# A change to a kernel

A Trainium2 kernel in raw Bass. Each change is traced through the code before it is run; then its result is given, and at the end why.

## The inputs

From the reference program:

~~~python
D_MODEL = 1024
BATCH = 1
SEQ = 256
DEPTH = 2
HEAD_DIM = 64
N_HEADS = D_MODEL // HEAD_DIM
MIX_WIDTH = N_HEADS * HEAD_DIM
N_MIXERS = 3
Q_BLOCK = 128
ROPE_THETA = 10000.0
EPS = 1e-6
NEG_INF = -1e30
BIG = 1e30
SCALE = HEAD_DIM ** -0.5
NSA_KV_HEADS = 4
NSA_CMP_LEN = 32
NSA_CMP_STRIDE = 16
NSA_SLC_LEN = 64
NSA_TOPK = 16
NSA_WINDOW = 512
NSA_Q_BLOCK = 64
A_IN = MIX_WIDTH + 6 * NSA_KV_HEADS * HEAD_DIM + 3 * N_HEADS + MIX_WIDTH
SWA_KV_HEADS = 2
SWA_WINDOW = 128
B_IN = MIX_WIDTH + 2 * SWA_KV_HEADS * HEAD_DIM + MIX_WIDTH
C_IN = 3 * MIX_WIDTH + N_HEADS + MIX_WIDTH
DEPTH_2 = 1
CHUNK = 64
N_META = 16
QBLK = 128
SB_HEADS = 8
SB_HEAD_DIM = D_MODEL // SB_HEADS
DF_HEADS = 8
DF_HEAD_DIM = D_MODEL // (2 * DF_HEADS)
SB_W = SB_HEADS * SB_HEAD_DIM
DF_QK_W = DF_HEADS * 2 * DF_HEAD_DIM
DF_V_W = DF_HEADS * 2 * DF_HEAD_DIM
IN_W = 3 * SB_W + 2 * DF_QK_W + DF_V_W
D_FF = -(-(8 * D_MODEL) // (3 * 256)) * 256
_drawn_inputs = setup_inputs
def setup_inputs(seed=0):
    out = dict(first_inputs(seed))
    for name, value in second_inputs(seed + 1).items():
        if name != "x":
            out[name + "_2"] = value
    return out
def setup_inputs(seed=0):
    import zlib
    import numpy as np
    out = dict(_drawn_inputs(seed))
    spreads = {}
    factors = {'norm_gains': 6.056,
     'a_q_gain': 8.0,
     'a_k_gain': 8.0,
     'a_cmp_pos': 3.177,
     'b_q_gain': 8.0,
     'b_k_gain': 8.0,
     'b_sinks': 64.0,
     'b_gate_2': 22.488,
     'lam_q1_2': 24.248,
     'subln_g_2': 71.064,
     'meta_2': 8.0,
     'norm_mix_g_2': 8.0,
     'w_gate_2': 4.451,
     'lam_k1_2': 7.657,
     'lam_q2_2': 8.0,
     'lam_k2_2': 8.0,
     'w_br_sb_2': 5.866,
     'norm_ffn_g_2': 8.0,
     'w_ffn_gate_2': 3.647,
     'w_ffn_up_2': 3.422,
     'w_ffn_down_2': 3.42}
    for name, (base, spread) in spreads.items():
        noise = np.random.default_rng([zlib.crc32(name.encode()), seed]).standard_normal(out[name].shape)
        drawn = base * np.exp(spread * noise) if base else spread * noise
        out[name] = jnp.asarray(drawn.astype(out[name].dtype))
    for name, factor in factors.items():
        out[name] = (out[name] * factor).astype(out[name].dtype)
    return out
~~~

## The kernel

This version passes the check below. Parts that the changes do not touch are left out, as marked.

~~~python
from contextlib import ExitStack
import numpy as np
import concourse.bass as bass
from concourse import mybir
F = mybir.dt.float32
R = mybir.dt.float32r
B16 = mybir.dt.bfloat16
I32 = mybir.dt.int32
ACT = mybir.ActivationFunctionType
ALU = mybir.AluOpType
X = mybir.AxisListType.X
P = 128
D = 1024
T = 256
KT = D // P
HD = 64
NH = 16
EPS = 1e-6
# ... lines 19 to 25 left out
RING = 4
SLOT = 1024
COL = (0, P + MP)
W_H = 2 * P + MP + P
KEYS = 2 * P + MP
C_ID, C_CB, C_CM, C_BM, C_IF, C_SM, C_END = 0, 128, 160, 192, 200, 232, 360
# ... lines 32 to 37 left out
    for tt in range(2):
# ... lines 39 to 59 left out
    first = {}
# ... lines 61 to 115 left out
def program(nc, io, out):
    chunks, first, NSUB = weight_plan(io)
    sub_of = []
    for n, (view, a, b, subs, how, s0) in enumerate(chunks):
        for j in range(subs):
            sub_of.append((n, j))
    with ExitStack() as ctx:
        def sb(name, shape, dt=F):
# ... lines 124 to 127 left out
        h_hi = sb("h_hi", [P, KT, W_H], R)
        h_lo = sb("h_lo", [P, KT, W_H], R)
        o1_hi = sb("o1_hi", [P, KT, T], R)
        o1_lo = sb("o1_lo", [P, KT, T], R)
        o2 = sb("o2", [P, 2, KT, T], R)
        o2_hi, o2_lo = o2[:, 0], o2[:, 1]
        ar = sb("ar", [P, 14848])
        xres = sb("xres", [P, 2, D])
        xn = sb("xn", [P, 2 * D])
        tmp = sb("tmp", [P, 1792])
# ... lines 138 to 140 left out
        id_slope = sb("id_slope", [P, 2, P], R)
        gb = sb("gb", [P, 6, HD])
        gcol = sb("gcol", [P, 56])
        sub_g = sb("sub_g", [P, P])
        small = sb("small", [P, 760])
        ps = [ctx.enter_context(nc.psum_tensor(f"bank{i}", [P, 512], F)) for i in range(8)]
        S = {}
# ... lines 148 to 162 left out
        ident = cst[:, C_ID:C_ID + P]
# ... lines 164 to 196 left out
        odf = ar[:, 4352:6400].rearrange("p (t n) -> p t n", t=2)
        merged = ar[:, 7424:9472].rearrange("p (a n) -> p a n", a=8)
# ... lines 199 to 217 left out
        r0, r1 = sm[:, 506:522], sm[:, 522:538]
# ... lines 219 to 221 left out
        osd = sm[:, 672:720]
# ... lines 223 to 226 left out
        vrep = tmp[0:64, 256:512].rearrange("p (g r c) -> p g r c", g=4, r=4)
        k2 = tmp[0:64, 512:576]
        k2s = tmp[0:64, 576:640]
        kcd = tmp[0:64, 640:768]
        w2 = tmp[0:64, 1536:1664].rearrange("p (k n) -> p k n", k=2)
        gain_row = tmp[:, 0:D]
        rstd_diag = tmp[:, D:D + T].rearrange("p (t n) -> p t n", t=2)
        def rawsub(s):
            n, j = sub_of[s]
            view, a, b, subs, how, s0 = chunks[n]
            t = raw[:, n % RAW, 0:a * b].rearrange("p (a b) -> p a b", a=a)
            if how == "rows":
                return t[:, j * a // subs:(j + 1) * a // subs, :], a // subs, b
            return t[:, :, j * b // subs:(j + 1) * b // subs], a, b // subs
# ... lines 241 to 246 stand in the diff
        block = ctx.enter_context(nc.Block())
        JOBS = (
            [(qt, hs, (0, 1)) for a in range(0, NH, 2) for qt, hs in ((1, (a,)), (1, (a + 1,)), (0, (a, a + 1)))],
# ... lines 250 to 252 left out
        JQ = (6, 3)
# ... lines 254 to 263 left out
        def _(sp):
# ... lines 265 to 270 left out
            def weights(n):
                view, a, b, subs, how, s0 = chunks[n]
# ... lines 273 to 290 left out
            sp.dma_start(sub_g[:, :], io["subln_g"].partition_broadcast(P)[:, 0]).then_inc(S["ld_misc"], 16)
# ... lines 292 to 313 left out
        def _(pe):
# ... lines 315 to 323 left out
            def tm_half(s, j, kt, xh_, xl_, banks, width=512, k_first=0, k_last=KT - 1):
                wh, wl = split(w_hi, s), split(w_lo, s)
                for i, (lh, ll) in enumerate(zip(xh_(kt), xl_(kt))):
                    last = three(ps[banks[i]][:, 0:width], lh, ll, wh[:, j, :], wl[:, j, :], kt == k_first, kt == k_last)
                return last
            def tm_panel(name_s, xh_, xl_, banks, width=512, rows=2):
                for q in range(KT // rows):
                    s = name_s + q
                    weights_ready(s)
                    for j in range(rows):
                        last = tm_half(s, j, rows * q + j, xh_, xl_, banks, width)
                    last.then_inc(S["sub_used"], 1)
# ... lines 336 to 345 left out
            hx = lambda t: lambda kt: [t[:, kt, COL[i]:COL[i] + P] for i in range(2)]
            hxm = lambda t: lambda kt: [t[:, kt, c:c + P] for c in (COL[0], COL[1], KEYS)]
            ox = lambda t: lambda kt: [t[:, kt, P * i:P * i + P] for i in range(2)]
# ... lines 349 to 361 left out
            def first_panel(name_s, xh_, xl_, banks, ready, base):
                for tt in range(2):
                    for q in range(4):
# ... lines 365 to 367 left out
                        if q % 2 == 0:
                            pe.wait_ge(S[ready], base + 2 * tt + q // 2 + 1)
# ... lines 370 to 375 left out
            def head_transposes(e0, base, srcs):
                for e, src in enumerate(srcs, e0):
                    if e >= 4:
                        pe.wait_ge(S["tq_dve"], base + e - 3)
# ... lines 380 to 391 left out
            def attention(phase, z0):
# ... lines 393 to 418 left out
                def pv(j):
                    qt, heads, brs = jobs[j]
                    quad = j // JQ[phase]
                    pe.wait_ge(S["pt_sb"], j0 + j + 1)
                    if j % JQ[phase] == 0 and quad >= 2:
                        pe.wait_ge(S["og_ready"], 4 * phase + quad - 1)
                    i = 0
                    for h in heads:
                        lo, c = 64 * (h % 2), T * (h // 2 % 2) + P * qt
                        g = h // KV[phase]
                        for br in brs:
                            for kt in range(qt + 1):
                                last = mm(ps[6 + quad % 2][lo:lo + 64, c:c + P], vv[br][:, kt, 64 * g:64 * g + 64],
                                          xn[:, 512 * (j % 2) + P * i:512 * (j % 2) + P * i + P],
# ... lines 433 to 435 left out
                for j in range(n + 3):
# ... lines 437 to 439 left out
                        z_tiles(phase, z0, 3 + j, 4 + j)
                    if 2 <= j <= n + 1:
# ... lines 442 to 455 stand in the diff
            pe.wait_ge(S["ld_rows"], 48)
            nc.tensor.transpose(ps[7][:, 0:56], rows_in, ident[0:56, 0:56]).then_inc(S["gcol_ps"], 1)
            tm_panel(first["a_q"] + 4, hx(h_hi), hx(h_lo), (2, 3))
            tm_panel(first["a_c"], hx(h_hi), hx(h_lo), (4, 5))
            pe.wait_ge(S["gcol_sb"], 1)
            tm_panel(first["a_s"], hx(h_hi), hx(h_lo), (6, 7))
            pe.wait_ge(S["rp_free"], 6)
            pe.wait_ge(S["rp_act"], 6)
            tm_panel(first["a_w"], hx(h_hi), hx(h_lo), (4, 5))
            tm_panel(first["a_gl"], hx(h_hi), hx(h_lo), (2, 3), width=48, rows=8)
# ... lines 466 to 495 left out
            nc.tensor.transpose(ps[3][:, 256:320], kcd, ident[0:64, 0:64]).then_inc(S["cm_ps3"], 1)
# ... lines 497 to 506 left out
            for j in range(4):
                last = nc.tensor.transpose(ps[3][:, P * j:P * j + P], pc[:, P * j:P * j + P], ident)
# ... lines 509 to 514 left out
                       pcT.rearrange("p (t h n) -> p t h n", t=2, h=2)[:, :, half, :], start=True, stop=True)
                if f % 2:
                    o.then_inc(S["cm_o"], 1)
# ... lines 518 to 524 stand in the diff
            pe.wait_ge(S["rp_free"], 12)
            tm_panel(first["b_kv"], hx(h_hi), hx(h_lo), (4, 5), width=256, rows=4)
            z_tiles(1, first["b_z"], 0, 2)
# ... lines 528 to 530 left out
            head_transposes(2, 12, q_tiles(1))
            z_tiles(1, first["b_z"], 2, 3)
            head_transposes(4, 12, k_tiles(2, 2))
# ... lines 534 to 540 stand in the diff
            last.then_inc(S["m_ps"], 1)
            pe.wait_ge(S["m_h"], 1)
            norm_transposes(2)
            for f in range(8):
                if f >= 4:
                    pe.wait_ge(S["fm_act"], f - 3)
                fm_tile(first["sq"] + f, hq(h_hi), hq(h_lo), ps[f % 4][:, 0:T], 2 if f == 0 else None)
            for f in range(8):
# ... lines 549 to 552 left out
                fm_tile(first["sk"] + f, hk(h_hi), hk(h_lo), ps[f % 4][:, 0:KEYS])
# ... lines 554 to 575 left out
            for quad in range(2):
                base = 12 * quad
                for hh in range(4):
                    h = 4 * quad + hh
                    b = ps[3 + hh % 2]
                    if hh >= 2:
                        pe.wait_ge(S["zb_sp"], 5 * quad + hh - 1)
# ... lines 583 to 591 left out
                for hh in range(4):
                    pe.wait_ge(S["zb_lo"], 5 * quad + hh + 1)
                    if hh >= 2:
                        pe.wait_ge(S["zb_la"], 5 * quad + hh - 1)
# ... lines 596 to 605 left out
                pe.wait_ge(S["zb_lo"], 5 * quad + 5)
# ... lines 607 to 614 left out
                pe.wait_ge(S["zb_a"], 5 * quad + 5)
                for hh in range(4):
                    h = 4 * quad + hh
                    pe.wait_ge(S["zb_am"], 4 * quad + hh + 1)
                    if hh >= 2:
                        pe.wait_ge(S["zb_olo"], 4 * quad + hh - 1)
# ... lines 621 to 634 left out
            def d_scores(u):
                h, c = u // 2, u % 2
                if c == 0:
                    pe.wait_ge(S["idsl"], h + 1)
# ... lines 639 to 646 left out
                mm(b[:, 160:448], dqT[lo:lo + 64, h, P:T], dkT[lo:lo + 64, h, 0:KEYS], start=False, stop=True).then_inc(S["d_ps"], 1)
            def d_transposes(h):
# ... lines 649 to 655 left out
                nc.tensor.transpose(ps[5][0:MP, P:T], w[:, 288:320], ident).then_inc(S["d_tr"], 1)
            def d_pv(h):
                pe.wait_ge(S["d_wt"], 2 * h + 2)
                if h >= 2:
                    pe.wait_ge(S["d_o"], h - 1)
# ... lines 661 to 677 left out
                    d_pv(h - 2)
            pe.wait_ge(S["gt_t"], 16)
            for f in range(8):
# ... lines 681 to 687 stand in the diff
                        k = 4 * half + j
                        last = nc.tensor.transpose(ps[4 + 2 * tt + half][:, P * j:P * j + P], odf[:, tt, P * k:P * k + P], ident)
                    last.then_inc(S["ot_ps"], 1)
            pe.wait_ge(S["ot_lo"], 12)
            for f in range(8):
                if f < 4:
                    pe.wait_ge(S["y_sb"], f + 5)
# ... lines 695 to 703 stand in the diff
            s = first["ffn"]
            def down(p, s):
                pe.wait_ge(S["f_lo"], p + 1)
# ... lines 707 to 727 left out
        def _(act):
            nxt = [0]
            A = nc.scalar.activation
            def split_hi_to(n):
                while nxt[0] < min(n, NSUB):
                    s = nxt[0]
                    c = sub_of[s][0]
                    act.wait_ge(S[f"raw{c % RAW}"], 16 * (c // RAW + 1))
                    if s >= RING:
                        act.wait_ge(S["sub_used"], s - RING + 1)
                    nc.scalar.copy(split(w_hi, s), rawsub(s)[0]).then_inc(S["hi_ready"], 1)
                    nxt[0] += 1
# ... lines 740 to 756 left out
            def head_item(done, bank, nq, v_dst, v_src, nth, free_need):
# ... lines 758 to 766 left out
                A(tmp[:, 1024:1024 + nq], ps[bank][:, 0:nq], ACT.Square).then_inc(S["rp_act"], 1)
            def q_hi(e, base, tt, half):
                act.wait_ge(S["tq_ps"], base + e + 1)
                b = tbank(e)[:, :].rearrange("p (a n) -> p a n", a=4)
                for u, (lo, inc) in enumerate(((0, "act"), (64, "tq_hi"))):
                    nc.scalar.copy(q_st[lo:lo + 64, 4 * half:4 * half + 4, u, P * tt:P * tt + P], b[lo:lo + 64]).then_inc(S[inc], 1)
            def key_hi(e, base, br, tt, groups):
                act.wait_ge(S["tq_ps"], base + e + 1)
# ... lines 775 to 820 left out
            s0 = first["a_q"]
            split_hi_to(s0 + 4)
            act.wait_ge(S["staged"], 1)
            A(tmp[:, 0:128], tmp[:, 128:256], ACT.Sin).then_inc(S["staged"], 1)
# ... lines 825 to 838 left out
            for tt in range(2):
                A(gate[:, tt].rearrange("p b h -> p (b h)"), ps[2 + tt][:, 0:48], ACT.Tanh, scale=0.5).then_inc(S["gl_t"], 1)
# ... lines 841 to 847 left out
            A(xg, xg, ACT.Tanh, scale=0.7978845608028654).then_inc(S["cm_t"], 1)
# ... lines 849 to 854 left out
            A(pc, pc, ACT.Exp).then_inc(S["cm_exp"], 1)
# ... lines 856 to 878 left out
            split_hi_to(first["b_out"] + RING)
            act.wait_ge(S["ld_meta"], 16)
            A(ar[0:META, D:2 * D], ar[0:META, 0:D], ACT.Square, accum_out=m_st[:, 0:1]).then_inc(S["m_sq"], 1)
            norm_stats(2, first["b_out"])
            split_hi_to(first["sq"] + RING)
            norm_hi(2)
            for f in range(8):
                split_hi_to(first["sq"] + f + RING)
                act.wait_ge(S["sub_used"], first["sq"] + f + 1)
                A(sqT[:, f, :], ps[f % 4][:, 0:T], ACT.Copy, scale=float(P) ** -0.5).then_inc(S["fm_act"], 1)
            split_hi_to(first["sv"] + RING)
            for j in range(2):
                split_hi_to(first["sv"] + 4 * j + 4 + RING - 1)
# ... lines 892 to 920 stand in the diff
                    w = 384 if hh < 4 else T
                    A(xn[:, 384 * hh:384 * hh + w], xn[:, 384 * hh:384 * hh + w], ACT.Exp).then_inc(S["zb_a"], 1)
                for hh in range(4):
                    split_hi_to(base + 8 + hh + RING - 1)
                    act.wait_ge(S["zb_o"], 4 * quad + hh + 1)
                    nc.scalar.copy(o1_hi[:, 4 * quad + hh, :], ps[3 + hh % 2][:, 0:T]).then_inc(S["zb_ohi"], 1)
# ... lines 927 to 932 stand in the diff
                if u >= 4:
                    act.wait_ge(S["d_tr"], h - 1)
                b = ps[2 + c]
                t = tmp[:, 896 * (h % 2) + 448 * c:896 * (h % 2) + 448 * c + 448]
                A(t[:, 0:160], b[:, 0:160], ACT.Exp, bias=nmax[:, 2 * u:2 * u + 1], accum_out=sums[:, 2 * u:2 * u + 1]).then_inc(S["act"], 1)
                A(t[:, 160:448], b[:, 160:448], ACT.Exp, bias=nmax[:, 2 * u + 1:2 * u + 2], accum_out=sums[:, 2 * u + 1:2 * u + 2]).then_inc(S["d_p"], 1)
                split_hi_to(first["gate"] + u + RING)
                act.wait_ge(S["sub_used"], first["gate"] + u + 1)
# ... lines 941 to 952 stand in the diff
            s = first["ffn"]
            a_hi = o2_hi[:, :, :].rearrange("p a n -> p (a n)")
            for p in range(FFP):
                split_hi_to(s + 2 + RING)
# ... lines 957 to 959 left out
                A(ffa[:, p % 2, :], ps[p % 2][:, :], ACT.Tanh, scale=0.5).then_inc(S["f_t"], 1)
                split_hi_to(s + 3 + RING)
# ... lines 962 to 964 left out
                nc.scalar.copy(a_hi[:, 512 * (p % 2):512 * (p % 2) + 512], ffa[:, 2 + p % 2, :]).then_inc(S["f_hi"], 1)
                s += 4 if p == 0 else 6
            split_hi_to(NSUB)
            for tt in range(2):
                act.wait_ge(S["x_new"], 14 + 2 * tt)
                A(xn[:, D * tt:D * tt + D], xres[:, tt, :], ACT.Square, accum_out=osd[:, 46 + tt:47 + tt]).then_inc(S["fin_sq"], 1)
        @block.vector
        def _(dve):
# ... lines 973 to 975 left out
            def link(ins):
                chain[0] += 1
                ins.then_inc(S["dve"], 1)
                dve.wait_ge(S["dve"], chain[0])
            def split_lo_to(n):
                while nxt[0] < min(n, NSUB):
# ... lines 982 to 985 left out
                    V.tensor_tensor(split(w_lo, s), rawsub(s)[0], split(w_hi, s).bitcast(F), ALU.subtract).then_inc(S["lo_ready"], 1)
                    nxt[0] += 1
            def norm_lo(n):
                for i in range(4):
# ... lines 990 to 992 left out
                    V.tensor_tensor(h_lo[:, 4 * half:4 * half + 4, c:c + P], ps[4 + i][:, :].rearrange("p (a n) -> p a n", a=4),
                                    h_hi[:, 4 * half:4 * half + 4, c:c + P].bitcast(F), ALU.subtract).then_inc(S["n_lo"], 1)
            def norm_gain(n, half, tt):
                dve.wait_ge(S[f"ld_gain{n}"], 16)
                a = 512 * half
                V.tensor_tensor(xn[:, D * tt + a:D * tt + a + 512], xres[:, tt, a:a + 512], gain_row[:, a:a + 512], ALU.mult).then_inc(S["n_xn"], 1)
            def rope_item(i, done_act, bank, heads, tab, tt, out, norm_i):
                w = heads * HD
                dve.wait_ge(S["rp_act"], done_act)
                if norm_i is not None:
                    link(V.tensor_reduce(rp_ss[:, 0:heads], tmp[:, 1024:1024 + w].rearrange("p (h d) -> p h d", d=HD), X, ALU.add))
                    V.tensor_scalar(rp_va[:, 0:heads], rp_ss[:, 0:heads], 1.0 / HD, EPS, ALU.mult, ALU.add).then_inc(S["rp_sum"], 1)
# ... lines 1005 to 1008 left out
                V.tensor_tensor(t1, b, bc(C, [P, heads, HD], 1), ALU.mult).then_inc(S["dve"], 1)
                V.tensor_tensor(t2[:, :, 0:32], b[:, :, 32:64], bc(Sn[:, 0:32], [P, heads, 32], 1), ALU.mult).then_inc(S["dve"], 1)
                V.tensor_tensor(t2[:, :, 32:64], b[:, :, 0:32], bc(Sn[:, 32:64], [P, heads, 32], 1), ALU.mult).then_inc(S["rp_free"], 1)
# ... lines 1012 to 1014 left out
                if norm_i is None:
                    V.tensor_tensor(out, bc(t1, [P, heads, 2, HD], 2), bc(t2, [P, heads, 2, HD], 2), ALU.add).then_inc(S["rp_out"], 1)
# ... lines 1017 to 1023 left out
                else:
                    V.tensor_tensor(out, t1, bc(rp_rs[:, 0:heads], [P, heads, HD], 2), ALU.mult).then_inc(S["rp_out"], 1)
# ... lines 1026 to 1035 left out
            def q_lo(e, base, hi_at, tt, half):
                dve.wait_ge(S["tq_hi"], hi_at + 1)
                b = tbank(e)[:, :].rearrange("p (a n) -> p a n", a=4)
                for u, (lo, to) in enumerate(((0, 64), (64, 0))):
                    dst = q_st[to:to + 64, 4 * half:4 * half + 4, u, P * tt:P * tt + P]
                    hi_ = q_st[lo:lo + 64, 4 * half:4 * half + 4, u, P * tt:P * tt + P]
                    V.tensor_tensor(dst, b[lo:lo + 64], hi_.bitcast(F), ALU.subtract).then_inc(S["tq_dve" if u else "dve"], 1)
# ... lines 1043 to 1052 left out
            def attention(phase, z0):
# ... lines 1054 to 1067 left out
                def weigh(j):
                    qt, heads, brs = jobs[j]
                    nb, c = 4 // (qt + 1), VROWS * (j % 8)
                    dve.wait_ge(S["p_exp"], j0 + j + 1)
                    f, sm_ = facs[:, c:c + nb], sums[:, c:c + nb]
                    if phase:
                        link(V.tensor_tensor(f, facs[:, 32 + c:32 + c + nb], sm_, ALU.add))
                        link(V.reciprocal(f, f))
                    else:
                        h = heads[0]
                        link(V.reciprocal(f, sm_))
                        fv = f.rearrange("p (h b) -> p h b", b=2)
                        link(V.tensor_tensor(fv, fv, gate[:, qt, 1:3, h:h + nb // 2].rearrange("p b h -> p h b"), ALU.mult))
                    t = tmp[:, 512 * (j % 3):512 * (j % 3) + 512].rearrange("p (r n) -> p r n", r=nb)
                    V.tensor_tensor(t, t, bc(f, [P, nb, P * (qt + 1)], 2), ALU.mult).then_inc(S["p_ready"], 1)
# ... lines 1083 to 1091 left out
                def low(q):
                    dve.wait_ge(S["ot_hi"], 4 * phase + q + 1)
                    for f in (2 * q, 2 * q + 1):
                        v = lambda t: t[:, f, 0:2 * COL[1]].rearrange("p (a b) -> p a b", b=COL[1])[:, :, 0:P]
                        V.tensor_tensor(v(h_lo), og[:, f, :].rearrange("p (a b) -> p a b", b=P), v(h_hi).bitcast(F), ALU.subtract)\
# ... lines 1097 to 1109 stand in the diff
                            dve.wait_ge(S["z_free"], 8 * phase + 8)
                        take(q)
                    q = quad_at(phase, j - 1)
                    if q is not None:
                        low(q)
            def out_lo(phase, th, tl):
                for i in range(4):
                    tt, half = i // 2, i % 2
                    dve.wait_ge(S["ot_hi"], 4 * phase + i + 1)
                    V.tensor_tensor(tl[:, 4 * half:4 * half + 4, P * tt:P * tt + P], ps[4 + i][:, :].rearrange("p (a n) -> p a n", a=4),
                                    th[:, 4 * half:4 * half + 4, P * tt:P * tt + P].bitcast(F), ALU.subtract).then_inc(S["ot_lo"], 1)
            def residual(n, s0):
                for panel in range(2):
                    split_lo_to(s0 + 4 * panel + 4 + RING - 1)
                    dve.wait_ge(S["sub_used"], s0 + 4 * panel + 4)
# ... lines 1125 to 1296 left out
            V.tensor_scalar(m_st[:, 1:2], m_st[:, 0:1], 1.0 / D, EPS, ALU.mult, ALU.add).then_inc(S["m_var"], 1)
# ... lines 1298 to 1328 left out
            def take_dqkv(n):
                while fill[0] < n:
                    i = fill[0]
                    if i < 16:
                        split_lo_to(first["dq"] + i + RING)
                        dve.wait_ge(S["sub_used"], first["dq"] + i + 1)
                        if i < 8:
                            V.tensor_scalar(dqT[:, i, :], ps[i % 2][:, 0:T], HD ** -0.5, None, ALU.mult).then_inc(S["fm_dve"], 1)
                        else:
                            V.tensor_copy(dkT[:, i - 8, :], ps[i % 2][:, 0:KEYS]).then_inc(S["fm_dve"], 1)
                    else:
                        split_lo_to(first["dq"] + i + RING)
                        if i % 4 == 3:
                            j = (i - 16) // 4
                            dve.wait_ge(S["sub_used"], first["dq"] + i + 1)
                            for k in range(3):
                                V.tensor_copy(dv[:, k, 512 * j:512 * j + 512], ps[k][:, :]).then_inc(S["dv_free"], 1)
                    fill[0] += 1
            sp_hi = o2_hi[:, :, :].rearrange("p a n -> p (a n)")
            sp_lo = o2_lo[:, :, :].rearrange("p a n -> p (a n)")
            dve.wait_ge(S["fm_dve"], 8)
            for quad in range(2):
                base = 12 * quad
                def sp_low(hh):
                    w = 384 if hh < 4 else T
                    dve.wait_ge(S["zb_hi"], 5 * quad + hh + 1)
                    V.tensor_tensor(sp_lo[:, 384 * hh:384 * hh + w], tmp[:, 768 + 384 * (hh % 2):768 + 384 * (hh % 2) + w],
                                    sp_hi[:, 384 * hh:384 * hh + w].bitcast(F), ALU.subtract).then_inc(S["zb_lo"], 1)
# ... lines 1357 to 1365 stand in the diff
                    if hh >= 2:
                        dve.wait_ge(S["zb_lo"], 5 * quad + hh - 1)
                    V.scalar_tensor_tensor(out=spt, in0=b[:, 0:w], scalar=0.0, in1=l, op0=ALU.max, op1=ALU.add).then_inc(S["zb_sp"], 1)
                    dve.wait_ge(S["zb_sp"], 5 * quad + hh + 1)
# ... lines 1370 to 1376 stand in the diff
                        sp_low(hh - 1)
                sp_low(4)
                dve.wait_ge(S["dve"], chain[0])
                for hh in range(5):
                    w = 384 if hh < 4 else T
                    b = ps[6 + hh % 2] if hh < 4 else ps[5]
                    take_dqkv(base + 4 + min(hh, 3))
                    dve.wait_ge(S["zb_r"], 5 * quad + hh + 1)
                    V.tensor_tensor(xn[:, 384 * hh:384 * hh + w], xn[:, 384 * hh:384 * hh + w], b[:, 0:w], ALU.add).then_inc(S["zb_la"], 1)
                for hh in range(4):
                    take_dqkv(base + 8 + hh)
                    dve.wait_ge(S["zb_ohi"], 4 * quad + hh + 1)
                    V.tensor_tensor(o1_lo[:, 4 * quad + hh, :], ps[3 + hh % 2][:, 0:T], o1_hi[:, 4 * quad + hh, :].bitcast(F), ALU.subtract)\
                        .then_inc(S["zb_olo"], 1)
            take_dqkv(24)
            pr = tmp[:, 0:P].rearrange("p (i d) -> p i d", i=2)
            lv = lamv.rearrange("p (a b) d -> p a b d", b=2)
            dve.wait_ge(S["zb_lo"], 10)
            dve.wait_ge(S["zb_abs"], 30)
            link(V.tensor_tensor(pr, lv[:, :, 0], lv[:, :, 1], ALU.mult))
            V.tensor_reduce(lam[:, 0:2], pr, X, ALU.add).then_inc(S["lam"], 1)
            dve.wait_ge(S["lam"], 2)
            link(V.tensor_tensor(lam[:, 4:5], lam[:, 3:4], lam[:, 2:3], ALU.subtract))
            link(V.tensor_scalar(lam[:, 5:6], lam[:, 4:5], -0.2, None, ALU.add))
            def d_max(u):
                dve.wait_ge(S["d_ps"], u + 1)
                b = ps[2 + u % 2]
# ... lines 1404 to 1409 stand in the diff
                    d_max(2 * h)
                    split_lo_to(first["gate"] + 2 * h + 3)
# ... lines 1412 to 1414 left out
                    t0 = tmp[:, 896 * (h % 2):896 * (h % 2) + 448]
                    t1 = tmp[:, 896 * (h % 2) + 448:896 * (h % 2) + 896]
# ... lines 1417 to 1426 left out
                if 1 <= h <= 8:
# ... lines 1428 to 1431 left out
                    V.tensor_copy(xn[:, 640 * (v % 2):640 * (v % 2) + 384], ps[4][:, 0:384]).then_inc(S["d_wt"], 1)
                    V.tensor_copy(xn[0:MP, 640 * (v % 2) + 384:640 * (v % 2) + 640], ps[5][0:MP, 0:T]).then_inc(S["d_wt"], 1)
                if h >= 2:
# ... lines 1435 to 1451 stand in the diff
                if f == 0:
                    dve.wait_ge(S["gt_t"], 16)
# ... lines 1454 to 1469 stand in the diff
            s = first["ffn"]
            a_hi = o2_hi[:, :, :].rearrange("p a n -> p (a n)")
            a_lo = o2_lo[:, :, :].rearrange("p a n -> p (a n)")
            for p in range(FFP):
# ... lines 1474 to 1484 left out
                V.tensor_tensor(a_lo[:, 512 * (p % 2):512 * (p % 2) + 512], ffa[:, 2 + p % 2, :], a_hi[:, 512 * (p % 2):512 * (p % 2) + 512].bitcast(F),
                                ALU.subtract).then_inc(S["f_lo"], 1)
# ... lines 1487 to 1493 left out
            for tt in range(2):
                dve.wait_ge(S["fin_sq"], tt + 1)
                V.tensor_scalar(osd[:, 32 + tt:33 + tt], osd[:, 46 + tt:47 + tt], 1.0 / D, EPS, ALU.mult, ALU.add).then_inc(S["fin_var"], 1)
# ... lines 1497 to 1502 left out
        def _(pool):
            G = nc.gpsimd
            def rstd(dst, var, wait, count, done):
                pool.wait_ge(S[wait], count)
                n = var.shape[-1]
                G.tensor_tensor(dst, var, mhalf[0:var.shape[0], 0:n], ALU.pow).then_inc(S[done], 1)
            def norm_rstd(n):
                for tt in range(2):
                    pool.wait_ge(S["n_sq"], 4 * n + tt + 3)
                    c = 2 * n + tt
                    G.tensor_scalar(st_var[:, c:c + 1], st_ss[:, n, tt, 0:1], st_ss[:, n, tt, 1:2], D * EPS, ALU.add, ALU.add).then_inc(S["n_ss"], 1)
                    pool.wait_ge(S["n_ss"], c + 1)
                    G.tensor_tensor(st_rs[:, c:c + 1], st_var[:, c:c + 1], mhalf[:, 0:1], ALU.pow).then_inc(S["n_rstd"], 1)
# ... lines 1516 to 1518 left out
                    G.tensor_scalar(rstd_diag[:, tt, :], ident, st_rs[:, c:c + 1], float(D) ** 0.5, ALU.mult, ALU.mult).then_inc(S["n_diag"], 1)
            def load_gain(n, row, wait, count):
                pool.wait_ge(S[wait], count)
                G.dma_start(gain_row, row.partition_broadcast(P)[:, 0]).then_inc(S[f"ld_gain{n}"], 16)
# ... lines 1523 to 1525 left out
            for t in (h_hi, h_lo):
                for c, n in ((P, MP), (KEYS, P)):
                    G.memset(t[:, :, c:c + n].bitcast(F), 0.0).then_inc(S["m_zero"], 1)
            pool.wait_ge(S["ld_stage"], 16)
            G.tensor_copy(cbf[:, P:3 * P], ar[:, 0:2 * P]).then_inc(S["conv"], 1)
            G.tensor_copy(crr[:, :], ar[:, G_TRI:G_END]).then_inc(S["conv"], 1)
            G.tensor_copy(cbf[:, 0:P], ident).then_inc(S["ident_ready"], 1)
# ... lines 1533 to 1538 left out
            for i in range(6):
                w = 8 if i < 4 else 2
                rstd(rp_rs[:, 0:w], rp_va[:, 0:w], "rp_sum", 9 + i, "rp_rstd")
            load_gain(2, io["norm_mix_g"], "pv", 36)
            rstd(m_st[:, 2:3], m_st[:, 1:2], "m_var", 1, "m_rstd")
            norm_rstd(2)
            for quad in range(2):
                for hh in range(4):
                    pool.wait_ge(S["zb_a"], 5 * quad + hh + 1)
                    a = xn[:, 384 * hh:384 * hh + 384]
                    G.tensor_tensor(a[:, 0:P], a[:, 0:P], cst[:, C_SM:C_SM + P], ALU.mult).then_inc(S["m_zero"], 1)
                    G.tensor_tensor(a[:, T:384], a[:, T:384], cst[:, C_SM:C_SM + P], ALU.mult).then_inc(S["zb_am"], 1)
            G.tensor_scalar(hbias, gcol[:, 8:24], 0.5, None, ALU.mult).then_inc(S["gl_free"], 1)
# ... lines 1552 to 1562 stand in the diff
                rstd(osd[:, 34 + tt:35 + tt], osd[:, 32 + tt:33 + tt], "fin_var", tt + 1, "fin_rstd")
_INS = {
    "x": "x", "positions": "positions", "norm_gains": "norm_gains", "a_w_in": "a_w_in", "a_q_gain": "a_q_gain", "a_k_gain": "a_k_gain",
# ... lines 1566 to 1593 left out
~~~

## The check

Each version is built for the chip and then run in the instruction-level simulator with its race detector on. The run must end, and the outputs must be finite and agree with the reference within bounds. A version can fail by a data race, a semaphore race, a deadlock, NaN or inf, wrong values, a read of memory that it has not written, or a refusal by the build. The simulator fills memory that was never written with NaN and refuses most reads of bytes that still belong to an earlier tile.

## Change 1, to the kernel above

~~~diff
--- before.py
+++ after.py
@@ -241,6 +241,9 @@
         def split(ring, s):
             _, a, b = rawsub(s)
             return ring[:, s % RING, 0:a * b].rearrange("p (a b) -> p a b", a=a)
+        def zb_log(hh):
+            return tmp[:, 384 * (hh % 2):384 * (hh % 2) + 384] if hh < 4 else tmp[:, 1536:1792]
+        ZB_LN = (5, 6, 13, 14, 15)
         def bc(ap, shape, at):
             return ap.unsqueeze(at).broadcast_to(shape)
         ctx.enter_context(nc.allow_low_precision(reason="float32r halves of exact splits"))
@@ -442,14 +445,15 @@
                         transposes(j - 2)
                     if j >= 3:
                         pv(j - 3)
-            def out_projection(phase, s0):
+            def out_projection(ready, base, step, s0, x, hi_lo):
+                th, tl = hi_lo
                 for q in range(4):
-                    pe.wait_ge(S["ot_lo"], 4 * phase + q + 1)
+                    pe.wait_ge(S[ready], base + step * (q + 1))
                     weights_ready(s0 + q)
                     for j in range(2):
-                        last = tm_half(s0 + q, j, 2 * q + j, hx(h_hi), hx(h_lo), (0, 1))
+                        last = tm_half(s0 + q, j, 2 * q + j, x(th), x(tl), (0, 1))
                     last.then_inc(S["sub_used"], 1)
-                tm_panel(s0 + 4, hx(h_hi), hx(h_lo), (2, 3))
+                tm_panel(s0 + 4, x(th), x(tl), (2, 3))
             pe.wait_ge(S["ld_cst"], 16)
             norm_transposes(0)
             first_panel(first["a_q"], hx(h_hi), hx(h_lo), (0, 1), "n_lo", 0)
@@ -518,7 +522,7 @@
             pe.wait_ge(S["cm_oacc"], 4)
             attention(0, za)
             pe.wait_ge(S["z_free"], 8)
-            out_projection(0, first["a_out"])
+            out_projection("ot_lo", 0, 1, first["a_out"], hx, (h_hi, h_lo))
             norm_transposes(1)
             first_panel(first["b_q"], hx(h_hi), hx(h_lo), (0, 1), "n_lo", 4)
             tm_panel(first["b_q"] + 4, hx(h_hi), hx(h_lo), (2, 3))
@@ -534,7 +538,7 @@
             pe.wait_ge(S["tq_dve"], 18)
             attention(1, first["b_z"])
             pe.wait_ge(S["z_free"], 16)
-            out_projection(1, first["b_out"])
+            out_projection("ot_lo", 4, 1, first["b_out"], hx, (h_hi, h_lo))
             pe.wait_ge(S["m_n"], 1)
             for k in range(KT):
                 last = nc.tensor.transpose(ps[4][:, META * k:META * k + META], ar[0:META, P * k:P * k + P], ident[0:META, 0:META])
@@ -681,7 +685,7 @@
                 if f >= 4:
                     pe.wait_ge(S["y_sb"], f - 3)
                 fm_tile(first["br_sb"] + f, om(o1_hi), om(o1_lo), ps[f % 4][:, 0:T])
-            pe.wait_ge(S["odn"], 2)
+            pe.wait_ge(S["odn"], 16)
             for tt in range(2):
                 for half in range(2):
                     for j in range(4):
@@ -695,9 +699,7 @@
                 else:
                     pe.wait_ge(S["y_df"], f - 3)
                 fm_tile(first["br_df"] + f, om(o2_hi), om(o2_lo), ps[f % 4][:, 0:T])
-            pe.wait_ge(S["mg_lo"], 8)
-            tm_panel(first["c_out"], ox(o1_hi), ox(o1_lo), (0, 1))
-            tm_panel(first["c_out"] + 4, ox(o1_hi), ox(o1_lo), (2, 3))
+            out_projection("mg_lo", 0, 2, first["c_out"], ox, (o1_hi, o1_lo))
             norm_transposes(3)
             a_hi = o2_hi[:, :, :].rearrange("p a n -> p (a n)").rearrange("p (i f n) -> p i f n", i=4, f=2)
             a_lo = o2_lo[:, :, :].rearrange("p a n -> p (a n)").rearrange("p (i f n) -> p i f n", i=4, f=2)
@@ -892,29 +894,35 @@
                 act.wait_ge(S["sub_used"], first["sv"] + 4 * j + 4)
                 for i in range(3):
                     nc.scalar.copy(sv[:, i, 512 * j:512 * j + 512], ps[(4, 0)[j] + i][:, :]).then_inc(S["sv_free"], 1)
+            def softplus_hi(quad, g):
+                act.wait_ge(S["zb_free"], 5 * quad + g + 1)
+                w = 384 if g < 4 else T
+                nc.scalar.copy(o2_hi[:, :, :].rearrange("p a n -> p (a n)")[:, 384 * g:384 * g + w],
+                               tmp[:, 768 + 384 * (g % 2):768 + 384 * (g % 2) + w]).then_inc(S["zb_hi"], 1)
             for quad in range(2):
                 base = first["dq"] + 12 * quad
-                for hh in range(6):
-                    if hh < 5:
+                n = 15 * quad
+                for group in ((0, 1), (2, 3, 4)):
+                    for hh in group:
                         split_hi_to(base + min(hh, 3) + RING - 1)
                         act.wait_ge(S["zb_ps"], 5 * quad + hh + 1)
-                        if hh >= 2 or quad:
-                            act.wait_ge(S["zb_sp"], 5 * quad + max(hh - 1, 0))
-                        w = 384 if hh < 4 else T
+                        if hh in (2, 3) or quad:
+                            act.wait_ge(S["zb_sp"], 5 * quad + (hh - 1 if hh in (2, 3) else 0))
+                        l = zb_log(hh)
                         b = ps[3 + hh % 2] if hh < 4 else ps[5]
-                        l = tmp[:, 384 * (hh % 2):384 * (hh % 2) + w]
-                        n = 15 * quad + 3 * hh
-                        A(l, b[:, 0:w], ACT.Abs).then_inc(S["zb_abs"], 1)
-                        act.wait_ge(S["zb_abs"], n + 1)
+                        A(l, b[:, 0:l.shape[-1]], ACT.Abs).then_inc(S["zb_abs"], 1)
+                        n += 1
+                        act.wait_ge(S["zb_abs"], n)
                         A(l, l, ACT.Exp, scale=-1.0).then_inc(S["zb_abs"], 1)
-                        act.wait_ge(S["zb_abs"], n + 2)
-                        A(l, l, ACT.Ln, bias=1.0).then_inc(S["zb_abs"], 1)
-                    if hh >= 1:
-                        g = hh - 1
-                        act.wait_ge(S["zb_free"], 5 * quad + g + 1)
-                        w = 384 if g < 4 else T
-                        nc.scalar.copy(o2_hi[:, :, :].rearrange("p a n -> p (a n)")[:, 384 * g:384 * g + w],
-                                       tmp[:, 768 + 384 * (g % 2):768 + 384 * (g % 2) + w]).then_inc(S["zb_hi"], 1)
+                        n += 1
+                        if hh in (2, 3):
+                            softplus_hi(quad, hh - 2)
+                    act.wait_ge(S["zb_abs"], n)
+                    for hh in group:
+                        A(zb_log(hh), zb_log(hh), ACT.Ln, bias=1.0).then_inc(S["zb_abs"], 1)
+                        n += 1
+                for hh in range(2, 5):
+                    softplus_hi(quad, hh)
                 for hh in range(5):
                     split_hi_to(base + 4 + min(hh, 4) + RING - 1)
                     act.wait_ge(S["zb_la"], 5 * quad + hh + 1)
@@ -927,6 +935,13 @@
             split_hi_to(first["gate"] + RING - 1)
             act.wait_ge(S["lam"], 1)
             A(lam[:, 2:4], lam[:, 0:2], ACT.Exp).then_inc(S["lam"], 1)
+            def df_squares(h):
+                act.wait_ge(S["d_o"], h + 1)
+                for tt in range(2):
+                    n = 2 * h + tt
+                    if n:
+                        act.wait_ge(S["odn_sq"], n)
+                    A(xn[:, 1280:1280 + P], odf[:, tt, P * h:P * h + P], ACT.Square, accum_out=osd[:, n:n + 1]).then_inc(S["odn_sq"], 1)
             for u in range(16):
                 h, c = u // 2, u % 2
                 act.wait_ge(S["d_max"], u + 1)
@@ -941,12 +956,19 @@
                 if u == 0:
                     act.wait_ge(S["pool"], 1)
                 A(gth[:, u, :], ps[u % 2][:, 0:T], ACT.Tanh, scale=0.5, bias=hbias[:, u:u + 1]).then_inc(S["gt_t"], 1)
+                if c == 1 and h >= 3:
+                    df_squares(h - 3)
+            split_hi_to(first["br_sb"] + RING - 1)
+            for h in range(5, 8):
+                df_squares(h)
             split_hi_to(first["br_sb"] + 7 + RING)
             out_hi(o2_hi)
-            for f in range(8):
-                split_hi_to(first["br_df"] + f + RING)
-                act.wait_ge(S["y_df"], f + 1)
-                nc.scalar.copy(o1_hi[:, f, :], merged[:, f, :]).then_inc(S["mg_hi"], 1)
+            for f in range(9):
+                if f < 8:
+                    split_hi_to(first["br_df"] + f + RING)
+                if f >= 1:
+                    act.wait_ge(S["y_df"], f)
+                    nc.scalar.copy(o1_hi[:, f - 1, :], merged[:, f - 1, :]).then_inc(S["mg_hi"], 1)
             norm_stats(3, first["c_out"])
             split_hi_to(first["ffn"] + RING)
             norm_hi(3)
@@ -1097,13 +1119,13 @@
                             .then_inc(S["ot_lo" if f % 2 else "dve"], 1)
                     chain[0] += 1
                 for j in range(n + 5):
-                    if 1 <= j <= n:
-                        weigh(j - 1)
                     split_lo_to(z0 + z_done(phase, j) + RING)
                     if phase and 1 <= j <= 5:
                         z_gate(phase, 2 + j)
                     if j < n:
                         maxima(j)
+                    if 1 <= j <= n:
+                        weigh(j - 1)
                     q = quad_at(phase, j)
                     if q is not None:
                         if q == 0:
@@ -1357,9 +1379,11 @@
                 for hh in range(5):
                     w = 384 if hh < 4 else T
                     b = ps[3 + hh % 2] if hh < 4 else ps[5]
-                    l = tmp[:, 384 * (hh % 2):384 * (hh % 2) + w]
+                    l = zb_log(hh)
                     spt = tmp[:, 768 + 384 * (hh % 2):768 + 384 * (hh % 2) + w]
-                    dve.wait_ge(S["zb_abs"], 15 * quad + 3 * hh + 3)
+                    if hh < 4:
+                        take_dqkv(base + hh)
+                    dve.wait_ge(S["zb_abs"], 15 * quad + ZB_LN[hh])
                     V.scalar_tensor_tensor(out=xn[:, 384 * hh:384 * hh + w], in0=b[:, 0:w], scalar=0.0, in1=l, op0=ALU.min, op1=ALU.subtract)\
                         .then_inc(S["dve"], 1)
                     chain[0] += 1
@@ -1370,7 +1394,6 @@
                     if hh < 4:
                         link(V.tensor_tensor(spt[:, 0:P], spt[:, 0:P], cst[:, C_SM:C_SM + P], ALU.mult))
                         V.tensor_tensor(spt[:, T:384], spt[:, T:384], cst[:, C_SM:C_SM + P], ALU.mult).then_inc(S["zb_free"], 1)
-                        take_dqkv(base + hh)
                     else:
                         V.tensor_scalar(spt, spt, 1.0, None, ALU.mult).then_inc(S["zb_free"], 1)
                     if hh >= 1:
@@ -1404,6 +1427,16 @@
                 V.tensor_reduce(nmax[:, 2 * u:2 * u + 1], b[:, 0:160], X, ALU.max, negate=True).then_inc(S["dve"], 1)
                 chain[0] += 1
                 V.tensor_reduce(nmax[:, 2 * u + 1:2 * u + 2], b[:, 160:448], X, ALU.max, negate=True).then_inc(S["d_max"], 1)
+            def df_variance(h):
+                dve.wait_ge(S["odn_sq"], 2 * h + 2)
+                V.tensor_scalar(osd[:, 16 + 2 * h:18 + 2 * h], osd[:, 2 * h:2 * h + 2], 1.0 / P, EPS, ALU.mult, ALU.add).then_inc(S["odn_var"], 1)
+            def df_scale(h):
+                dve.wait_ge(S["odn_rstd"], h + 1)
+                for tt in range(2):
+                    o = odf[:, tt, P * h:P * h + P]
+                    V.scalar_tensor_tensor(out=o, in0=o, scalar=r1[:, 2 * h + tt:2 * h + tt + 1], in1=sub_g[:, :], op0=ALU.mult, op1=ALU.mult)\
+                        .then_inc(S["odn"], 1)
+            dve.wait_ge(S["pool"], 1)
             for h in range(10):
                 if h < 8:
                     split_lo_to(first["gate"] + 2 * h + 2)
@@ -1435,17 +1468,16 @@
                     v = h - 2
                     dve.wait_ge(S["d_pv"], v + 1)
                     V.tensor_copy(odf[:, :, P * v:P * v + P], ps[6 + v % 2][:, 0:T].rearrange("p (t n) -> p t n", t=2)).then_inc(S["d_o"], 1)
-            dve.wait_ge(S["d_o"], 8)
-            sqb = xn[:, :].rearrange("p (h d) -> p h d", d=P)
-            ov = odf.rearrange("p t (h d) -> p (t h) d", d=P)
+                if h >= 4:
+                    df_variance(h - 4)
+                if h >= 5:
+                    df_scale(h - 5)
             split_lo_to(first["br_sb"] + RING - 1)
-            link(V.tensor_tensor(sqb, ov, ov, ALU.mult))
-            link(V.tensor_reduce(osd[:, 0:16], sqb, X, ALU.add))
-            V.tensor_scalar(osd[:, 16:32], osd[:, 0:16], 1.0 / P, EPS, ALU.mult, ALU.add).then_inc(S["odn_var"], 1)
-            dve.wait_ge(S["odn_rstd"], 1)
-            link(V.tensor_tensor(ov, ov, bc(r1[:, 0:16], [P, 16, P], 2), ALU.mult))
-            dve.wait_ge(S["pool"], 1)
-            V.tensor_tensor(ov, ov, bc(sub_g[:, :], [P, 16, P], 1), ALU.mult).then_inc(S["odn"], 2)
+            df_variance(6)
+            df_scale(5)
+            df_variance(7)
+            df_scale(6)
+            df_scale(7)
             for f in range(8):
                 split_lo_to(first["br_sb"] + f + RING)
                 dve.wait_ge(S["sub_used"], first["br_sb"] + f + 1)
@@ -1454,16 +1486,16 @@
                 V.scalar_tensor_tensor(out=merged[:, f, :], in0=gth[:, f, :], scalar=1.0, in1=ps[f % 4][:, 0:T], op0=ALU.add, op1=ALU.mult)\
                     .then_inc(S["y_sb"], 1)
             out_lo(2, o2_hi, o2_lo)
-            for f in range(9):
+            for f in range(10):
                 if f < 8:
                     split_lo_to(first["br_df"] + f + RING)
                     dve.wait_ge(S["sub_used"], first["br_df"] + f + 1)
                     t = tmp[:, 1280 + T * (f % 2):1280 + T * (f % 2) + T]
                     link(V.scalar_tensor_tensor(out=t, in0=gth[:, 8 + f, :], scalar=1.0, in1=ps[f % 4][:, 0:T], op0=ALU.add, op1=ALU.mult))
                     V.tensor_tensor(merged[:, f, :], merged[:, f, :], t, ALU.add).then_inc(S["y_df"], 1)
-                if f >= 1:
-                    dve.wait_ge(S["mg_hi"], f)
-                    V.tensor_tensor(o1_lo[:, f - 1, :], merged[:, f - 1, :], o1_hi[:, f - 1, :].bitcast(F), ALU.subtract).then_inc(S["mg_lo"], 1)
+                if f >= 2:
+                    dve.wait_ge(S["mg_hi"], f - 1)
+                    V.tensor_tensor(o1_lo[:, f - 2, :], merged[:, f - 2, :], o1_hi[:, f - 2, :].bitcast(F), ALU.subtract).then_inc(S["mg_lo"], 1)
             residual(3, first["c_out"])
             split_lo_to(first["ffn"] + RING)
             norm_lo(3)
@@ -1552,11 +1584,13 @@
             pool.wait_ge(S["ld_misc"], 96)
             pool.wait_ge(S["gl_free"], 1)
             G.tensor_scalar(sub_g[:, :], sub_g[:, :], 0.8, None, ALU.mult).then_inc(S["pool"], 1)
-            for h in range(8):
-                if h >= 2:
-                    pool.wait_ge(S["d_ps"], 2 * (h - 1))
-                G.tensor_scalar(id_slope[:, h % 2, :], ident, -(2.0 ** -(h + 1)), None, ALU.mult).then_inc(S["idsl"], 1)
-            rstd(r1[:, 0:16], osd[:, 16:32], "odn_var", 1, "odn_rstd")
+            for h in range(12):
+                if h < 8:
+                    if h >= 2:
+                        pool.wait_ge(S["d_ps"], 2 * (h - 1))
+                    G.tensor_scalar(id_slope[:, h % 2, :], ident, -(2.0 ** -(h + 1)), None, ALU.mult).then_inc(S["idsl"], 1)
+                if h >= 4:
+                    rstd(r1[:, 2 * h - 8:2 * h - 6], osd[:, 2 * h + 8:2 * h + 10], "odn_var", h - 3, "odn_rstd")
             load_gain(3, io["norm_ffn_g"], "d_tr", 8)
             norm_rstd(3)
             for tt in range(2):
~~~

### Trace

1. Hunks in order.
 - Adds `zb_log` (`tmp[0:384]`, `tmp[384:768]`, `tmp[1536:1792]`) and `ZB_LN`.
 - PE `out_projection` takes semaphore, base, step, operands; two calls are rewritten.
 - PE waits `odn` for 16.
 - The `c_out` projection replaces one wait `mg_lo >= 8` by steps of two, banks 0 to 3.
 - ACT softplus is regrouped: `zb_abs`, `zb_hi`, banks 3, 4, 5.
 - ACT gains `df_squares` (`odn_sq`, `xn[1280:1408]`, `osd`); the `mg_hi` copies lag by one.
 - DVE: `weigh` moves behind `maxima`; `zb_abs` thresholds change and `take_dqkv` moves forward; variance and scaling go per head; `mg_lo` lags by two.
 - Pool: `rstd` goes per head.

2. `zb_abs` counts. Group (0,1): Abs0=1, Exp0=2, Abs1=3, Exp1=4, a wait for 4, then Ln0=5, Ln1=6. Group (2,3,4): 7 to 12, a wait for 12, then Ln=13, 14, 15. `ZB_LN = (5, 6, 13, 14, 15)` agrees. Quad 1 starts at 15, and the later wait for 30 still holds.

3. Could a log buffer be overwritten early? hh=2 reuses `tmp[0:384]` after `zb_sp >= 5*quad+1`, the second DVE read of hh=0; hh=3 waits for +2. hh=4 has its own columns, past `spt`, which ends at 1536. In quad 1, hh=0, 1 and 4 wait for `zb_sp >= 5`, so every quad 0 reader is done.

4. Could the regrouping deadlock? DVE at hh=1 takes item 0, raises `zb_sp` 2 and `zb_free` 2, then needs `zb_hi` 1. ACT gives that after Exp2, which needs `zb_ps` 3 and `zb_sp` 1. DVE at hh=2 needs `zb_abs` 13, hence scores 3 and 4 of PE. Those ask for `zb_sp` 2, already raised. The moved `take_dqkv(base + hh)` evacuates item 1 before that wait, so a PE item 3 wanting bank 1 is not held. In quad 1, `take_dqkv(12)` evacuates item 11 first. The printed waits form no cycle; PE lines 583 to 591 are left out.

5. Attention order: `maxima(j)` now precedes `weigh(j-1)`. The body of `maxima` is left out, including its use of `facs`; `weigh` reads slot `(j-1) % 8` while `maxima` handles j. Nothing printed makes them overlap.

6. Per-head normalisation. `df_squares(0)` runs on ACT at u=7, waits `d_o >= 1` (DVE h=2) and gives `odn_sq` 2. DVE h=4 waits for 2, writes `osd[16:18]`, and raises `odn_var` 1. Pool h=4 first issues `idsl` 5, then reads `osd[:, 16:18]` into `r1[:, 0:2]`; DVE h=5 scales head 0. The last trip: `odn_sq` 16, `odn_var` 8, Pool h=11 reads `osd[30:32]` into `r1[14:16]`. `odn` counts 8*2 = 16, as PE waits.

7. Does the scratch `xn[1280:1408]` collide? `d_wt` copies end at 640+640 = 1280. The softplus tiles in `xn` were consumed before `d_o`. The ACT writes wait on their own predecessor, and DVE waits for `odn_sq` 16 before any later `xn` write. DVE reads `sub_g` after `pool >= 1`. The in-place scale of `odf` follows the ACT read through `odn_sq`, `odn_var`, `odn_rstd`. Creation of `odn_sq` is in lines left out.

8. Could ACT block in front of `df_squares(5)`? `split_hi_to(br_sb + RING - 1)` equals gate+19 if the sixteen gate pieces directly precede, which u=15 already reached. Pool's `load_gain(3)` now comes after `odn_var` 8, later than the DVE reads of `tmp` in the head loop.

9. The `c_out` operands: is piece pair 2q, 2q+1 ready at `mg_lo >= 2*(q+1)`? DVE iteration f emits number f-1, for tile f-2; q=0 gets tiles 0 and 1. The data are ready.

10. What did the removed wait also protect? `mg_lo >= 8` implied `y_df` 8, so DVE had read every result in banks 0 to 3. Now `mg_lo` 2 is raised at the end of DVE iteration 3, implying only `y_df` 4. PE's last `br_df` tile, f=7, waited for `y_df >= f-3 = 4`, no more. Yet tile 4 sits in `ps[0]` and tile 5 in `ps[1]`, read in DVE iterations 4 and 5. The projection's `tm_half(..., (0, 1))` writes both banks at once with start on kt=0.

11. Does the weight wait close this? With `c_out` = `br_df` + 8, DVE splits the low half of piece `c_out` at the head of iteration 5: `split_lo_to(br_df + 5 + 4)`. That follows iteration 4's read of `ps[0]`, whose `link` waits for it, so bank 0 is covered. But it precedes iteration 5's `scalar_tensor_tensor` with `in1=ps[f % 4]`, bank 1. The high half comes in ACT's f=5 trip ahead of its `y_df` wait. The body of `weights_ready` is left out; by its name and use it covers that piece only.

12. The open interval: DVE raises `lo_ready` for `c_out`, then reads `ps[1][:, 0:256]`. PE, holding `mg_lo` 2 and that piece, writes `ps[0]`, then `ps[1][:, 0:512]`. No `y_df` 6 stands between them. q=1 would wait for `mg_lo` 4 (iteration 5's end), but q=0 has already written bank 1. The Trainium skill's page "PSUM — Partial Sum Buffer" says a TensorE write and a VectorE read of one bank and quadrant at once raise a collision, and asks for a semaphore guard by bank. In the two attention calls, `z_free` waits stand directly before the projection; here nothing does.

13. Banks 2 and 3: `tm_panel(s0 + 4)` follows q=3's wait for `mg_lo` 8, hence `y_df` 8; these are ordered.

14. Weighing: softplus and head pipelines hold on the printed lines. The early projection leaves the write of `ps[1]` unordered against DVE's read of `br_df` tile 5. PE still runs tiles 6 and 7 in between, so values would often survive, but the ordering is absent and a race detector would be expected to report it. Residual doubt lies in the left-out helper and semaphore list. The forecast is a data race on bank 1.

Verdict before the run: it fails with a data race (chance of passing: 17 in 100).

### Result

The version failed with a data race.

~~~text
PsumBankConflict: PSUM bank conflict (core 0): PE WRITE(bank1) and the earlier DVE READ(bank1) both use PSUM bank 1, partitions 0-31, and nothing orders them: the earlier instruction is DVE instruction #862 and engine PE is only synchronized with DVE instructions through #861.
Prior Instruction I-9790 : DVE TensorScalarPtr wait:S[sub_used]>=141 out=[dt.float32@tmp_set+1536:[[1792, 128], [1, 256]]] in=[dt.float32@ar_set+3328:[[14848, 128], [1, 256]], 1, dt.float32@bank1_set:[[512, 128], [1, 256]]] op0=AluOpType.add reverse0=False op1=AluOpType.mult reverse1=False apply_transpose=False is_tensor_scalar_addr=False is_scalar_tensor_tensor=True is_tensor_tensor_scan=False negate_second_output=False  update:S[dve]++1
Current Instruction I-4847 :  PE Matmult out=[dt.float32@bank1_set:[[512, 128], [1, 512]]] in=[dt.float32r@w_hi_set+3072:[[4096, 128], [1, 512]], dt.float32r@o1_hi_set+128:[[2048, 128], [1, 128]]] start_tensor_calc=True stop_tensor_calc=False tile_size=(128, 128) tile_position=(0, 0) 
~~~

## Trying a fix

Steps 10 to 12 found it: `in1=ps[f % 4]` is I-9790 at f=5 (`gth` tile 13 at `ar` 3328, `tmp` 1536); I-4847 is q=0, kt=0 writing `bank1`. Before that write PE needs `y_df` 6; one wait ahead of the call supplies it and keeps the stepped projection.

~~~diff
--- before.py
+++ after.py
@@ -700,4 +700,5 @@
                     pe.wait_ge(S["y_df"], f - 3)
                 fm_tile(first["br_df"] + f, om(o2_hi), om(o2_lo), ps[f % 4][:, 0:T])
+            pe.wait_ge(S["y_df"], 6)
             out_projection("mg_lo", 0, 2, first["c_out"], ox, (o1_hi, o1_lo))
             norm_transposes(3)
~~~

`y_df` 6 follows the linked reads of tiles 4 and 5, so banks 0 and 1 are free. Tiles 6 and 7 sit in banks 2 and 3, guarded by `mg_lo` 8. DVE iteration 5 needs only PE tiles already issued before the new wait, so no cycle arises. The remaining risk is a second fault later in the program, in the lines left out around the residual and the final norm, which the first error hid. Chance of passing: 90 in 100.

The patched version passed the check.

The run confirms that `y_df` 6 orders the bank 1 read before the projection; the patched version was not run on a chip. The patch cures the fault. It gives up the overlap of q=0 with DVE trip 5 up to that trip's `y_df` increment and makes q=0's wait for `mg_lo` 2 redundant, since trip 4 has by then raised 3; the projection can still overlap trips 6 to 9. No second place to mend shows in the printed lines.

## Why change 1 failed

The rule is that an engine may rewrite a PSUM bank and quadrant only once another engine's last read of that bank and quadrant is ordered before the write; the message names bank 1, partitions 0-31, and says that nothing orders the two. The skill's PSUM page agrees.

On a chip. By that page, a chip on which the two overlap raises `PSUM_COLLISION` and reads wrong data. A write that lands first replaces tile 5's result.

Before the change, `pe.wait_ge(S["mg_lo"], 8)` protected these lines: it implied all eight `y_df` increments.

The trace in hindsight. Steps 10 to 12 decided it, and they hold. The message bears them out closely, since PE is synchronised exactly up to the DVE instruction before the read.

Step 11 took `c_out` = `br_df` + 8 and the scope of `weights_ready` from lines left out. The ring slot of the PE operand and the `sub_used` count agree with the first, though a slot fixes the piece only modulo 4, and "#861" fits the second.

Steps 4, 5 and 7 also leaned on unprinted parts: PE's lines 583 to 591, the body of `maxima`, and the creation of `odn_sq`. The patched version keeps all three changes and passes, so under this check those doubts are settled. Step 13's ordering of banks 2 and 3 holds there too.

To carry over. When one wait for a full count is split into stepped waits so that a matmul can start sooner, list what else the full count implied, and check for each PSUM bank it overwrites that the last reader is still ordered before the write, by its own semaphore value or, as for bank 0 here, through another wait.
